# A change to a kernel

A Trainium2 kernel in raw Bass. Each change is traced through the code before it is run; then its result is given, and at the end why.

## The inputs

From the reference program:

~~~python
D_MODEL = 1024
BATCH = 1
SEQ = 512
DEPTH = 2
DEC_BATCH = 8
DEC_SEQ = 4
PAST_LEN = 1024
PAGE_SIZE = 128
R_HEADS = 4
R_DK = 128
R_DV = 256
R_CHUNK = 128
R_QK = R_HEADS * R_DK
R_V = R_HEADS * R_DV
M_HEADS = 8
M_DH = 64
M_W = M_HEADS * M_DH
M_BLOCK = 256
M_TOPK = 3
M_QBLOCK = 128
ROPE_THETA = 10000.0
D_FF = -(-8 * D_MODEL // (3 * 256)) * 256
IN_WIDTH = 2 * R_QK + 2 * R_V + 3 * M_W + 2 * D_MODEL
NORM_EPS = 1e-6
kernel_name = "hybrid_retention_moba_decoder_step"
_drawn_inputs = setup_inputs
def setup_inputs(seed: int = 0) -> dict:
    key = jax.random.key(seed)
    ks = jax.random.split(key, 18)
    f32 = jnp.float32
    n_pages = PAST_LEN // PAGE_SIZE
    n_pool = (DEC_BATCH * n_pages * 5) // 4
    def nrm(k, shape, scale):
        return jax.random.normal(k, shape, f32) * scale
    perm = jax.random.permutation(ks[5], n_pool)[: DEC_BATCH * n_pages]
    return {
        "x_prompt": nrm(ks[0], (BATCH, SEQ, D_MODEL), 1.0),
        "x_sample": nrm(ks[1], (DEC_BATCH, DEC_SEQ, D_MODEL), 1.0),
        "cache_k": nrm(ks[2], (DEPTH, n_pool, PAGE_SIZE, M_HEADS, M_DH), 1.0),
        "cache_v": nrm(ks[3], (DEPTH, n_pool, PAGE_SIZE, M_HEADS, M_DH), 1.0),
        "state_ret": nrm(ks[4], (DEPTH, DEC_BATCH, R_HEADS, R_DK, R_DV), 1.0),
        "page_table": perm.reshape(DEC_BATCH, n_pages).astype(jnp.int32),
        "g_mix": 1.0 + nrm(ks[6], (DEPTH, D_MODEL), 0.02),
        "w_in": nrm(ks[7], (DEPTH, D_MODEL, IN_WIDTH), D_MODEL ** -0.5),
        "w_br_ret": nrm(ks[8], (DEPTH, R_V, D_MODEL), R_V ** -0.5),
        "w_br_att": nrm(ks[9], (DEPTH, M_W, D_MODEL), M_W ** -0.5),
        "w_out": nrm(ks[10], (DEPTH, D_MODEL, D_MODEL), D_MODEL ** -0.5),
        "g_ffn": 1.0 + nrm(ks[11], (DEPTH, D_MODEL), 0.02),
        "w_gu": nrm(ks[12], (DEPTH, D_MODEL, 2 * D_FF), D_MODEL ** -0.5),
        "w_down": nrm(ks[13], (DEPTH, D_FF, D_MODEL), D_FF ** -0.5),
        "g_final": 1.0 + nrm(ks[14], (D_MODEL,), 0.02),
    }
def setup_inputs(seed=0):
    import zlib
    import numpy as np
    out = dict(_drawn_inputs(seed))
    spreads = {}
    factors = {'g_ffn': 2.758, 'g_final': 2.861}
    for name, (base, spread) in spreads.items():
        noise = np.random.default_rng([zlib.crc32(name.encode()), seed]).standard_normal(out[name].shape)
        drawn = base * np.exp(spread * noise) if base else spread * noise
        out[name] = __import__('jax').numpy.asarray(drawn.astype(out[name].dtype))
    for name, factor in factors.items():
        out[name] = (out[name] * factor).astype(out[name].dtype)
    return out
~~~

## The kernel

This version passes the check below. Parts that the changes do not touch are left out, as marked.

~~~python
from contextlib import ExitStack, contextmanager
import numpy as np
import concourse.bass as bass
from concourse import mybir
F32 = mybir.dt.float32
F32R = mybir.dt.float32r
I32 = mybir.dt.int32
ALU = mybir.AluOpType
ACT = mybir.ActivationFunctionType
AX = mybir.AxisListType.X
P = 128
D_MODEL, SEQ, DEPTH = 1024, 512, 2
DEC_B, DEC_L, PAST, PAGE = 8, 4, 1024, 128
# ... lines 14 to 18 left out
N = SEQ + NS
HALF = N // 2
# ... lines 21 to 29 left out
UC = 256
# ... lines 31 to 39 left out
PHASES = [("mqk", 4, 20), ("mv", 2, 10), ("rqk", 4, 20), ("rv", 4, 20), ("br_att", 8, 16), ("rg", 4, 8),
          ("br_ret", 8, 16), ("out", 4, 8), ("gu", 22, 44), ("down", 16, 8)]
U0, T0, _u, _t = {}, {}, 0, 1
for _n, _a, _b in PHASES:
    U0[_n], T0[_n] = _u, _t
# ... lines 45 to 47 left out
X0 = {"rg": KT, "br_ret": 2 * KT, "out": 3 * KT, "gu": 4 * KT, "down": 4 * KT + FT}
S0N = {"br_att": 0, "rg": KT, "br_ret": 2 * KT, "gu": 3 * KT}
V0N = {"rg": 0, "br_ret": KT, "gu": 2 * KT}
# ... lines 51 to 89 left out
    same = b[:, None] == b[None, :]
# ... lines 91 to 129 left out
def build(nc, x_prompt, x_sample, cache_k, cache_v, state_ret, page_table, g_mix, w_in, w_br_ret, w_br_att,
# ... lines 131 to 134 left out
    def at(name, shape, dt=F32, off=None):
# ... lines 136 to 148 left out
    XH, XL = at("XH", [P, KT, N], F32R), at("XL", [P, KT, N], F32R)
# ... lines 150 to 157 left out
    RSTDB = at("RSTDB", [P, N])
    EAOFF = top[0]
    assert EAOFF == TOP_RSTDB + 4 * N
    EA = at("EA", [P, 2, N])
# ... lines 162 to 170 left out
    XS = EA[:, 0, 0:512].rearrange("p (a c) -> p a c", a=2)
    RO1, RO2 = EA[:, 1, 0:256], EA[:, 1, 256:512]
    DIAG = EA[:].rearrange("p a n -> p (a n)")[:, 0:TT * P].rearrange("p (t c) -> p t c", t=TT)
# ... lines 174 to 197 left out
    GREG = R1 + 32 * N
# ... lines 199 to 201 left out
    RVS = at("RVS", [P, 256], F32, GREG + TT * 2048 + 16384)
# ... lines 203 to 209 left out
    KM = at("KM", [P, DEC_B, P], F32, GREG + 4096)
# ... lines 211 to 232 left out
    PS = ctx.enter_context(nc.psum_tensor("PS", [P, 8, 512], F32))
# ... lines 234 to 245 left out
    tile_done, tile_free = sem("tile_done"), sem("tile_free")
# ... lines 247 to 309 left out
        slot, before = (r - V_STEP) % 3, (r - V_STEP) // 3
# ... lines 311 to 348 left out
    def _(sp):
# ... lines 350 to 353 left out
        with sp.Fori(0, DEPTH) as lay:
# ... lines 355 to 397 left out
            run("rg", w_in, C_RG, 2)
            with sp.Fori(0, 4) as i:
                full(U0["br_ret"] + 2 * i, 0, w_in, KT, C_GR + i * UC)
                full(U0["br_ret"] + 2 * i + 1, 1, w_br_ret, KT, i * UC)
# ... lines 402 to 439 left out
    def _(pool):
# ... lines 441 to 443 left out
        pool.memset(SM[:, 87:88], 0.0).then_inc(tile_free, 3)
# ... lines 445 to 450 left out
        with pool.Fori(0, DEPTH) as lay:
# ... lines 452 to 455 left out
            hold(pool, tile_free, lay * NT + T0["rqk"] + 2)
# ... lines 457 to 486 left out
            for k in range(KT):
                hold(pool, x_lo, lay * NX + X0["br_ret"] + k + 1)
# ... lines 489 to 505 left out
    def _(pe):
        def square_sums(count, bank=4):
# ... lines 508 to 538 left out
        x, kk = (XH, XL), list(range(KT))
        with pe.Fori(0, DEPTH) as lay:
# ... lines 541 to 550 left out
            def first_tile(f):
# ... lines 552 to 558 left out
                pe.wait_ge(tile_free, lay * NT + T0["mqk"] + (max(2, f - 1) if f else 1))
# ... lines 560 to 562 left out
                for k in kk:
# ... lines 564 to 570 left out
            def token_part(name, f, ks):
# ... lines 572 to 577 left out
                if ks[0] == 0:
                    split_ready(U0[name] + u)
                    pe.wait_ge(tile_free, lay * NT + T0[name] + f + 1)
# ... lines 581 to 589 left out
            def feature_tile(tile, pair, slot, cols, c0, kts, rhs, first=True, final=True, part=None,
                             depth=4):
                wh = WH[:, slot, 0:len(kts) * cols].rearrange("p (k c) -> p k c", c=cols)
                wl = WL[:, slot, 0:len(kts) * cols].rearrange("p (k c) -> p k c", c=cols)
                hi, lo = rhs
                if first:
                    pe.wait_ge(tile_free, lay * NT + tile + 3 - depth)
                for i, k in enumerate(kts):
                    if part is not None and k not in part:
                        continue
                    for a, w, x in ((0, wh, hi), (1, wh, lo), (2, wl, hi)):
                        for h in range(2):
                            block = x[k] if isinstance(x, list) else x[:, k, :]
                            last = pe.matmul(PS[:, 2 * pair + h, 0:HALF], w[:, i, c0:c0 + P],
                                             block[:, h * HALF:(h + 1) * HALF],
                                             start=first and i == 0 and a == 0,
                                             stop=final and i == len(kts) - 1 and a == 2)
                if final:
                    last.then_inc(tile_done, 1)
                return last
            def unit2_late(u, slot, tile, rhs, x_at):
                split_ready(u)
                kk = range(KT)
                pe.wait_ge(x_lo, x_at - 2)
                feature_tile(tile, 2 * slot, slot, UC, 0, kk, rhs, final=False, part=kk[:6])
                feature_tile(tile + 1, 2 * slot + 1, slot, UC, P, kk, rhs, final=False, part=kk[:6])
                pe.wait_ge(x_lo, x_at)
                feature_tile(tile, 2 * slot, slot, UC, 0, kk, rhs, first=False, part=kk[6:])
                feature_tile(tile + 1, 2 * slot + 1, slot, UC, P, kk, rhs, first=False, part=kk[6:])
            def unit2(u, slot, tile, kts, rhs):
                split_ready(u)
                feature_tile(tile, 2 * slot, slot, UC, 0, kts, rhs)
                feature_tile(tile + 1, 2 * slot + 1, slot, UC, P, kts, rhs)
# ... lines 623 to 647 left out
            def sample_kv(j):
                if j == 3:
                    pe.wait_ge(tile_free, lay * NT + T0["rqk"] + 2)
# ... lines 651 to 683 left out
            def attend(s):
# ... lines 685 to 690 left out
                elif t == 0:
                    pe.wait_ge(tile_free, lay * NT + T0["rqk"] + 4)
# ... lines 693 to 703 left out
            token_part("rqk", 0, kk)
            for s in range(16):
                if s + 2 < 16:
                    scores(s + 2)
                if s == 3:
                    token_part("rqk", 1, kk[6:])
                if s:
                    attend(s - 1)
                if s == 1:
                    pe.wait_ge(tile_free, lay * NT + T0["rqk"] + 3)
                    token_part("rqk", 1, kk[:3])
                if s == 2:
                    token_part("rqk", 1, kk[3:6])
                if s == 15:
                    pe.wait_ge(s_exp, lay * 16 + 15)
                    token_part("rqk", 2, kk)
# ... lines 720 to 758 left out
            for q in range(NG * N_PAGES):
                if q == N_PAGES:
                    for f in range(N_PAGES + 3, N_PAGES + 5):
                        token_part("rqk", f, kk)
                if q + 1 < NG * N_PAGES:
                    turn_keys(q + 1, (0, 1))
                if q + 1 < NG * N_PAGES:
                    token_part("rqk", filler(q), kk[:4])
                    turn_keys(q + 1, (2, 3))
                    token_part("rqk", filler(q), kk[4:])
# ... lines 769 to 803 left out
            for g in range(NG):
                for p in range(N_PAGES):
                    for f in value_tiles(g, p):
                        token_part("rv", f, kk)
# ... lines 808 to 811 left out
                        to_columns(0)
            pe.wait_ge(rot_free, lay * 40 + 42)
            pe.wait_ge(tile_free, lay * NT + T0["br_att"] + 2)
            transposes([rows_of(RQ, j) for j in range(4)] + [key_rows(j) for j in range(4)], 8, ((6, 7), (2, 3)),
                       sample_rkv)
            def inner(c):
                if c:
                    pe.wait_ge(in_masked, lay * 5 + c)
                for h in range(R_HEADS):
                    last = pe.matmul(PS[:, 4, h * P:(h + 1) * P], RTT[:, 4 + h, c * P:(c + 1) * P],
                                     RTT[:, h, c * P:(c + 1) * P], start=True, stop=True)
                last.then_inc(in_done, 1)
            def outs(c):
                pe.wait_ge(in_masked, lay * 5 + c + 1)
                if c:
                    pe.wait_ge(st_ready, lay * 4 + c)
                    pe.wait_ge(ot_act, lay * 5 + c)
                    pe.wait_ge(ot_dve, lay * 5 + c)
                for h in range(R_HEADS):
                    last = pe.matmul(out_bank(h), IND[:, h * P:(h + 1) * P], RV[:, c, h * 256:(h + 1) * 256],
                                     start=True, stop=c == 0)
                    if c:
                        last = pe.matmul(out_bank(h), QD[:, h * P:(h + 1) * P], ST[:, h, :], start=False, stop=True)
                last.then_inc(o_done, 1)
            def states(c):
                pe.wait_ge(kd_ready, lay * 5 + c + 2)
                for h in range(R_HEADS):
                    last = pe.matmul(PS[:, 2 + h // 2, (h % 2) * 256:(h % 2 + 1) * 256],
                                     RK[:, c, h * P:(h + 1) * P], RV[:, c, h * 256:(h + 1) * 256],
                                     start=True, stop=True)
                last.then_inc(st_done, 1)
            def turn(c):
                pe.wait_ge(o_scaled, lay * 5 + c + 1)
                for j in range(8):
                    last = pe.transpose(PS[:, 5 + j // 4, (j % 4) * P:(j % 4 + 1) * P], RV[:, c, j * P:(j + 1) * P], IDENT)
                last.then_inc(ot_done, 1)
            inner(0)
            for c in range(4):
                tile = T0["br_att"] + 4 * c
                split_ready(U0["br_att"] + 2 * c)
                if c == 0:
                    pe.wait_ge(kd_ready, lay * 5 + 1)
                    pe.wait_ge(rvs_ready, lay + 1)
                feature_tile(tile, 0, 0, UC, 0, kk, x, depth=1)
                if c == 0:
                    pe.wait_ge(mos_lo, lay * 2 + 2)
                outs(c)
                feature_tile(tile + 1, 0, 0, UC, P, kk, x, depth=1)
                states(c)
                split_ready(U0["br_att"] + 2 * c + 1)
                feature_tile(tile + 2, 0, 1, UC, 0, kk[:4], (MOH, MOL), depth=1)
                if c < 3:
                    inner(c + 1)
                feature_tile(tile + 3, 0, 1, UC, P, kk[:4], (MOH, MOL), depth=1)
                turn(c)
            for h in range(R_HEADS):
                last = pe.matmul(PS[32 * h:32 * h + 32, 4, 0:NS], RTT[:, 4 + h, SEQ:N], RTT[:, h, SEQ:N],
                                 start=True, stop=True)
            last.then_inc(in_done, 1)
            split_ready(U0["rg"])
            feature_tile(T0["rg"], 0, 0, UC, 0, kk, x, depth=1)
            pe.wait_ge(ot_act, lay * 5 + 4)
            pe.wait_ge(ot_dve, lay * 5 + 4)
            pe.wait_ge(in_masked, lay * 5 + 5)
            pe.wait_ge(qm_ready, lay + 1)
            pe.wait_ge(st_ready, lay * 4 + 4)
            pe.wait_ge(kd_ready, lay * 5 + 5)
            pe.wait_ge(km_ready, lay + 1)
            for b in range(DEC_B):
                pe.wait_ge(s0_in[b % 4], (lay * 2 + b // 4 + 1) * 16)
                if b:
                    pe.wait_ge(sn_ready, lay * 8 + b)
                for h in range(R_HEADS):
                    last = pe.matmul(PS[32 * h:32 * h + 32, 5, 0:256], QM[:, h, b * 32:(b + 1) * 32],
                                     S0[:, b % 4, h, :], start=b == 0, stop=b == DEC_B - 1)
                if b == 0:
                    for h in range(R_HEADS):
                        r = slice(NS * h, NS * h + NS)
                        pe.matmul(PS[r, 5, 0:256], IND[r, 0:NS], RVS[r, :], start=False, stop=False)
                if b == DEC_B - 1:
                    last.then_inc(so_done, 1)
                for h in range(R_HEADS):
                    r = slice(NS * h, NS * h + NS)
                    last = pe.matmul(PS[:, (2, 3, 4, 6)[h], 0:256], KM[r, b, :], RVS[r, :], start=True, stop=True)
                last.then_inc(ss_done, 1)
                if b + 1 < DEC_B:
                    if b % 2:
                        split_ready(U0["rg"] + (b + 1) // 2)
                    feature_tile(T0["rg"] + b + 1, 0, (b + 1) // 2 % 2, UC, (b + 1) % 2 * P, kk, x, depth=1)
            split_ready(U0["br_ret"])
            feature_tile(T0["br_ret"], 0, 0, UC, 0, kk, x, depth=1)
            pe.wait_ge(sn_ready, lay * 8 + 8)
            pe.wait_ge(o_scaled, lay * 5 + 5)
            for j in range(2):
                last = pe.transpose(PS[:, 4 + j, 0:P], QM[:, 0, j * P:(j + 1) * P], IDENT)
            last.then_inc(ot_done, 1)
            feature_tile(T0["br_ret"] + 1, 1, 0, UC, P, kk, x)
            pe.wait_ge(tile_free, lay * NT + T0["br_ret"] + 2)
            pe.wait_ge(ot_act, lay * 5 + 5)
            pe.wait_ge(ot_dve, lay * 5 + 5)
            pe.wait_ge(x_lo, lay * NX + X0["rg"] + KT)
            unit2(U0["br_ret"] + 1, 1, T0["br_ret"] + 2, kk, (ROH, ROL))
            with pe.Fori(1, 4) as i:
                unit2(U0["br_ret"] + 2 * i, 0, T0["br_ret"] + 4 * i, kk, x)
                unit2(U0["br_ret"] + 2 * i + 1, 1, T0["br_ret"] + 4 * i + 2, kk, (ROH, ROL))
            for j in range(2):
                if j == 0:
                    unit2_late(U0["out"], 0, T0["out"], (MH, ML), lay * NX + X0["br_ret"] + KT)
                else:
                    unit2(U0["out"] + j, j, T0["out"] + 2 * j, kk, (MH, ML))
            with pe.Fori(1, 2) as i:
                for j in range(2):
                    unit2(U0["out"] + 2 * i + j, j, T0["out"] + 4 * i + 2 * j, kk, (MH, ML))
            unit2_late(U0["gu"], 0, T0["gu"], x, lay * NX + X0["out"] + KT)
            square_sums(2 * lay + 2, 6)
            split_ready(U0["gu"] + 1)
            feature_tile(T0["gu"] + 2, 2, 1, UC, 0, kk, x, final=False, part=kk[:5])
            spread(2 * lay + 2, (6, 7))
            feature_tile(T0["gu"] + 2, 2, 1, UC, 0, kk, x, first=False, part=kk[5:])
            pe.wait_ge(rt_taken, 2 * lay + 2)
            feature_tile(T0["gu"] + 3, 3, 1, UC, P, kk, x)
            with pe.Fori(1, NC // 2) as i:
                for j in range(2):
                    unit2(U0["gu"] + 2 * i + j, j, T0["gu"] + 4 * i + 2 * j, kk, x)
            def seven(f, j):
                at_c, s = w_chunks(j), f - NC
                c_bank, a_bank, f_bank = 4 * j, 4 * j + 1, 4 * j + 2
                a_hi, a_lo = a_part(f, j, 0), a_part(f, j, 1)
                t1, t2 = (0, 1) if j else (1, 0)
                def a_chunk(name):
                    return a_hi[:, at_c[name] - 1, :], a_lo[:, at_c[name] - 1, :]
                def t_chunk(pair, n):
                    return pair(f, 0)[:, n, :], pair(f, 1)[:, n, :]
                def product(q, w, bank, n, start=False):
                    if isinstance(f, int) and f == NC:
                        pe.wait_ge(q_lo, lay * 7 + n)
                    wh, wl = (v.rearrange("p (k c) -> p k c", c=P) for v in w)
                    for k in range(HK):
                        for m, (a, b) in enumerate(((wh, q[0]), (wh, q[1]), (wl, q[0]))):
                            last = pe.matmul(PS[:, bank, 0:HALF], a[:, k, :], b[:, k, :],
                                             start=start and k == m == 0, stop=k == HK - 1 and m == 2,
                                             skip_group_check=not start)
                    return last
                def copies(n):
                    pe.wait_ge(copied, lay * (4 * NSU) + 4 * s + n)
                pe.wait_ge(la_ready, lay * NSU + s + 1)
                pe.wait_ge(tile_free, lay * NT + 2 * f + T0["gu"])
                product(Q11, a_chunk("11"), a_bank, 1, start=True).then_inc(prod, 1)
                pe.wait_ge(l12_ready, lay * NSU + s + 1)
                product(QS1, t_chunk(t12, t1), f_bank, 2, start=True).then_inc(prod, 1)
                copies(1)
                product(QS2, t_chunk(t12, t2), a_bank, 3).then_inc(prod, 1)
                product(Q12, a_chunk("21"), c_bank, 4).then_inc(prod, 1)
                pe.wait_ge(lo_ready, lay * NU + f + (U0["gu"] + 3))
                copies(3)
                product(QS3, t_chunk(t34, 0), a_bank, 5).then_inc(prod, 1)
                product(QS4, a_chunk("22"), f_bank, 6).then_inc(prod, 1)
                copies(4)
                product(Q22, t_chunk(t34, 1), a_bank, 7).then_inc(tile_done, 2)
            seven(NC, 0)
            seven(NC + 1, 1)
            seven(NC + 2, 0)
            seven(NC + 3, 1)
            with pe.Fori(NC // 2 + 2, FT // 2) as i:
                for j in range(2):
                    seven(2 * i + j, j)
            def down_pair(i, depth):
                for m in range(2):
                    for j in range(2):
                        u, tile = U0["down"] + 4 * i + 2 * m + j, T0["down"] + 2 * i + m
                        split_ready(u)
                        pe.wait_ge(x_lo, lay * NX + (X0["gu"] + (FT // 2 if j == 0 else FT)))
                        last = feature_tile(tile, m, j, P, 0, range(11 * j, 11 * j + 11), (HIDDEN_HI, HIDDEN_LO),
                                            j == 0, j == 1, depth=depth)
# ... lines 986 to 990 left out
        pe.wait_ge(tile_free, DEPTH * NT + 3)
# ... lines 992 to 1003 left out
    def _(act):
# ... lines 1005 to 1030 left out
        with act.Fori(0, DEPTH) as lay:
# ... lines 1032 to 1041 left out
            def value_tile(name, f, dst, bank):
                u, t = row_tile(name, f)
                act.wait_ge(tile_done, lay * NT + T0[name] + f + 1)
                act.activation(dst[:, u * UC:(u + 1) * UC], PS[:, bank, 0:UC],
                               ACT.Copy, scale=RT[:, t:t + 1]).then_inc(tile_free, 1)
            def to_rotate(f):
# ... lines 1048 to 1051 left out
                act.activation(XS[:, f % 2, :], PS[:, bank, cols], ACT.Copy,
                               scale=(RT if u < 2 else RTK)[:, t:t + 1]).then_inc(tile_free, 1)
            for u in range(4):
# ... lines 1055 to 1057 left out
                for f in range(u * TT, (u + 1) * TT):
# ... lines 1059 to 1061 left out
                    act.activation(XS[:, f % 2, :], PS[:, first_bank(f), 0:UC], ACT.Copy,
                                   scale=RT[:, t:t + 1]).then_inc(tile_free, 1)
# ... lines 1064 to 1160 left out
            def sample_value(f):
                h = f // TT
                act.wait_ge(tile_done, lay * NT + T0["rv"] + f + 1)
                act.activation(RVP[:, h // 2, h % 2 * UC:(h % 2 + 1) * UC], PS[:, row_bank("rv", f)[0], 0:UC],
                               ACT.Copy, scale=RT[:, TT - 1:TT]).then_inc(tile_free, 1)
# ... lines 1166 to 1185 left out
            for j in range(0, 8, 2):
# ... lines 1187 to 1189 left out
                if j == 4:
                    act.wait_ge(rs_done, lay + 1)
                    act.activation(RVS[:], PS[:, 1, 0:UC], ACT.Copy).then_inc(rvs_ready, 1)
# ... lines 1193 to 1210 left out
            def sig(tile, dst, src, e):
                act.wait_ge(tile_free, lay * NT + tile + 3)
                act.activation(EB[:, dst, :], EA[:, src, :], ACT.Sigmoid).then_inc(sig_done, 1)
# ... lines 1214 to 1222 left out
            def gate_tile(k):
                sig(k + T0["rg"], k % 2, k % 2, k)
                act.wait_ge(val_ready, lay * NVAL + k + (V0N["rg"] + 1))
                act.activation(ROH[:, k, 0:SEQ], ROT[:, k, 0:SEQ], ACT.Copy).then_inc(hi_val, 1)
            ahead("rg", 0, 0, 2)
            for b in range(DEC_B):
                gate_tile(b)
                if b in (1, 3, 5):
                    ahead("rg", (b + 1) // 4, (b + 1) // 2 % 2, 2)
# ... lines 1232 to 1235 left out
            ahead("br_ret", 0, 0, 2)
# ... lines 1237 to 1242 left out
            def branch_ret(i):
                for j in range(2):
                    if not (isinstance(i, int) and j == 0):
                        ahead("br_ret", i, j, 2)
                    for m in range(2):
                        if j == 0:
                            sig(4 * i + (T0["br_ret"] + m), m, m, 0)
                        else:
                            hold(act, val_ready, lay * NVAL + 2 * i + (V0N["br_ret"] + m + 1))
# ... lines 1252 to 1256 left out
            with act.Fori(0, 2) as i:
                for j in range(2):
                    ahead("out", i, j, 2)
                    for m in range(2):
                        k = 4 * i + (2 * j + m)
                        x_parts(bass.ds(k, 1), bass.ds(8 * lay + k + 16, 1),
                                (tile_free, lay * NT + k + (T0["out"] + 3)), (2 * lay + 1) * KT + k)
            def gu(i, j):
                sig(4 * i + (2 * j + T0["gu"]), 0, 0, 0)
                hold(act, val_ready, lay * NVAL + 2 * i + (V0N["gu"] + j + 1))
                act.activation(AH[:, bass.ds(2 * i + j, 1), :], EA[:, 1:2, :], ACT.Copy).then_inc(hi_val, 1)
# ... lines 1268 to 1306 left out
            def hidden_high(f):
                hold(act, val_ready, lay * NVAL + f + (V0N["gu"] + 1))
                dst = HIDDEN_HI[f].unsqueeze(1) if isinstance(f, int) else AH[:, bass.ds(f, 1), :]
                act.activation(dst, EA[:, 1:2, :], ACT.Copy).then_inc(hi_val, 1)
# ... lines 1311 to 1371 left out
            def down(i, m):
# ... lines 1373 to 1375 left out
                x_parts(bass.ds(k, 1), bass.ds(24 * lay + k + 8, 1),
                        (tile_free, lay * NT + k + (T0["down"] + 3)), (2 * lay + 2) * KT + k)
# ... lines 1378 to 1386 left out
    def _(dve):
        own = Order(dve, dve_own)
        pair = [PS[:, 2 * p:2 * p + 2, 0:HALF] for p in range(4)]
        def halves(a):
            return a.rearrange("p (h c) -> p h c", h=2)
        RB = halves(RSTDB[:])
        def variance(count, bank=4):
            dve.wait_ge(nsum, count)
            dve.tensor_scalar(VAR, PS[:, bank, 0:TT], 1.0 / D_MODEL, EPS, ALU.mult, ALU.add).then_inc(nvar, 1)
# ... lines 1396 to 1403 left out
        def low_x(m, gcol, hi, squared):
# ... lines 1405 to 1409 left out
            dve.tensor_tensor(EB[:, 1, :], EB[:, 1, :], EB[:, 0, :], ALU.add).then_inc(sq_added, 1)
# ... lines 1411 to 1413 left out
        dve.tensor_reduce(STK, IDENT.rearrange("p (j c) -> p c j", c=NS), AX, ALU.add).then_inc(stk_ready, 1)
# ... lines 1415 to 1436 left out
        with dve.Fori(0, DEPTH) as lay:
# ... lines 1438 to 1442 left out
            def half_split(u, slot, part):
                dve.wait_ge(hi_ready, lay * NU + u + 1)
                c = slice(part * 4 * UC, (part + 1) * 4 * UC)
                ins = dve.tensor_tensor(WL[:, slot, c], RAW[:, slot, c], WH[:, slot, c].bitcast(F32), ALU.subtract)
                if part == 1:
                    ins.then_inc(lo_ready, 1)
            def ahead(name, i, j, n=8 * UC):
                split(2 * i + (U0[name] + j + 1), (j + 1) % 2, n)
            def rotate(src, dst, cos, sin, n, heads, pairs, before):
# ... lines 1452 to 1465 left out
                dve.tensor_tensor(d[1], b1, b2, ALU.add).then_inc(rot_free, 1)
# ... lines 1467 to 1478 left out
            for u in range(4):
# ... lines 1480 to 1482 left out
                for f in range(u * TT, (u + 1) * TT):
                    t = row_tile("mqk", f)[1]
                    dve.wait_ge(tile_free, lay * NT + T0["mqk"] + f + 3)
# ... lines 1486 to 1503 left out
            def row_max(s):
# ... lines 1505 to 1507 left out
                own.mark(dve.tensor_tensor(d, d, cl("causal").unsqueeze(1).to_broadcast([P, 2, P]), ALU.add))
# ... lines 1509 to 1532 left out
            def select(g):
# ... lines 1534 to 1536 left out
                own.mark(dve.tensor_tensor(mine, mine, cl("own")[:, g * NS:(g + 1) * NS], ALU.add))
                own.mark(dve.tensor_reduce(BS, blocks, AX, ALU.add))
# ... lines 1539 to 1550 left out
                own.mark(dve.tensor_tensor(BM[:, 0:4], BM[:, 0:4], PEN, ALU.add))
# ... lines 1552 to 1556 left out
                dve.tensor_scalar(BIAS[:, 0:4], PEN, BIAS[:, 4:5], None, ALU.add).then_inc(sel_ready, 1)
            def inverse_sum(g):
                dve.wait_ge(e_done, lay * 2 + g + 1)
                own.mark(dve.tensor_reduce(SRI[:, g:g + 1], ES, AX, ALU.add))
# ... lines 1561 to 1577 left out
            def rotated(f):
                u, t = row_tile("rqk", f)
                dve.wait_ge(tile_free, lay * NT + T0["rqk"] + f + 3)
# ... lines 1581 to 1615 left out
            split_at("rv", 2)
            sample_probs_turned(1)
            own_head(0)
            split_at("rv", 3)
            attended_sample(0)
            split_at("br_att", 0)
            own_head(1)
            for j in range(1, 8, 2):
                dve.wait_ge(tr_done, lay * 16 + 8 + j + 1)
                dve.tensor_copy(RTT[:, j, 0:SEQ], PS[:, 2, :])
                dve.tensor_copy(RTT[:, j, SEQ:N], PS[:, 3, 0:NS]).then_inc(tr_dve, 1)
                if j == 3:
                    dve.wait_ge(rs_done, lay + 1)
                    dve.tensor_scalar(RKS[:], PS[:, 0, 0:P], cl("kdecs"), None, ALU.mult).then_inc(kd_ready, 1)
            attended_sample(1)
            for t in range(TT - 1):
                k = RK[:, t, :].rearrange("p (h c) -> p h c", c=P)
                dve.tensor_tensor(k, k, cl("kdec").unsqueeze(2).to_broadcast([P, 4, P]), ALU.mult).then_inc(kd_ready, 1)
            dve.wait_ge(tr_act, lay * 8 + 8)
            dve.wait_ge(tr_dve, lay * 8 + 8)
            def decayed(c):
                dve.wait_ge(o_done, lay * 4 + c)
                dve.tensor_tensor(QD.rearrange("p (h c) -> p h c", c=P), RTT[:, 0:4, c * P:(c + 1) * P],
                                  cl("qdt").rearrange("p (h c) -> p h c", c=P), ALU.mult)
            def masked(c):
                dve.wait_ge(in_done, lay * 5 + c + 1)
                dve.tensor_tensor(IND, PS[:, 4, :], cl("dect"), ALU.mult).then_inc(in_masked, 1)
            def variances(c, k):
                dve.wait_ge(ssq_ready, lay * 5 + c + 1)
                dve.tensor_scalar(RMS[:, 0:k], SSQ[:, 0:k], 1.0 / R_DV, EPS, ALU.mult, ALU.add).then_inc(var_ready, 1)
            def out_turned(c):
                dve.wait_ge(ot_done, lay * 5 + c + 1)
                dve.tensor_copy(ROT[:, 4:8, c * P:(c + 1) * P], PS[:, 6, :].rearrange("p (k c) -> p k c", c=P))\
                    .then_inc(ot_dve, 1)
            def done(tile):
                dve.wait_ge(tile_done, lay * NT + tile + 1)
            def scaled(tile, p, dst):
                done(tile)
                dve.tensor_tensor(halves(dst), pair[p], RB, ALU.mult).then_inc(tile_free, 1)
            def branch_att(c, m):
                tile = T0["br_att"] + 4 * c + 2 + m
                dve.wait_ge(sig_done, lay * NSIG + 2 * c + (S0N["br_att"] + m + 1))
                done(tile)
                dve.tensor_tensor(halves(G1[:, 2 * c + m, :]), pair[0], halves(EB[:, m, :]), ALU.mult).then_inc(tile_free, 1)
            def new_state(c):
                dve.wait_ge(st_done, lay * 4 + c + 1)
                if c == 0:
                    dve.tensor_copy(ST[:].rearrange("p (a b) c -> p a (b c)", a=2), PS[:, 2:4, :]).then_inc(st_ready, 1)
                else:
                    dve.wait_ge(st_ready, lay * 4 + c)
                    for h in range(R_HEADS):
                        last = dve.scalar_tensor_tensor(
                            out=ST[:, h, :], in0=ST[:, h, :], scalar=G_CHUNK[h],
                            in1=PS[:, 2 + h // 2, (h % 2) * 256:(h % 2 + 1) * 256], op0=ALU.mult, op1=ALU.add)
                    last.then_inc(st_ready, 1)
            masked(0)
            dve.wait_ge(xt_kept, lay * 16 + 16)
            for c in range(4):
                tile = T0["br_att"] + 4 * c
                ahead("br_att", c, 0, 4 * UC)
                scaled(tile, 0, EA[:, 0, :])
                if c < 3:
                    decayed(c + 1)
                variances(c, R_HEADS)
                scaled(tile + 1, 0, EA[:, 1, :])
                new_state(c)
                branch_att(c, 0)
                if c < 3:
                    masked(c + 1)
                ahead("br_att", c, 1)
                branch_att(c, 1)
                out_turned(c)
            own.mark(dve.memset(QM[:], 0.0))
            own.wait()
            dve.tensor_tensor(diag(QM, 0), RTT[:, 0:4, SEQ:N].rearrange("p h (b q) -> p h b q", q=DEC_L),
                              cl("qds").rearrange("p (h b q) -> p h b q", h=4, q=DEC_L), ALU.mult).then_inc(qm_ready, 1)
            dve.wait_ge(in_done, lay * 5 + 5)
            dve.tensor_tensor(IND[:, 0:NS], PS[:, 4, 0:NS], cl("decs"), ALU.mult).then_inc(in_masked, 1)
            dve.wait_ge(kd_ready, lay * 5 + 5)
            dve.tensor_tensor(KM[:], RKS[:].unsqueeze(1).to_broadcast([P, DEC_B, P]),
                              cl("seqm").unsqueeze(2).to_broadcast([P, DEC_B, P]), ALU.mult).then_inc(km_ready, 1)
            def gate_scaled(k):
                done(k + T0["rg"])
                dve.tensor_tensor(halves(EA[:, k % 2, :]), pair[0], RB, ALU.mult).then_inc(tile_free, 1)
            def gated(k):
                m = k % 2
                dve.wait_ge(sig_done, lay * NSIG + k + (S0N["rg"] + 1))
                own.mark(dve.tensor_tensor(EA[:, m, :], EA[:, m, :], EB[:, m, :], ALU.mult))
                own.wait()
                own.mark(dve.tensor_copy(SGATE[:, k, :], EA[:, m, SEQ:N]))
                dve.tensor_tensor(ROT[:, k, 0:SEQ], EA[:, m, 0:SEQ], ROT[:, k, 0:SEQ], ALU.mult).then_inc(val_ready, 1)
            def low_gated(k):
                dve.wait_ge(hi_val, lay * NX + X0["rg"] + k + 1)
                dve.tensor_tensor(ROL[:, k, 0:SEQ], ROT[:, k, 0:SEQ], ROH[:, k, 0:SEQ].bitcast(F32), ALU.subtract)
            half_split(U0["rg"] + 1, 1, 0)
            for b in range(DEC_B):
                gate_scaled(b)
                dve.wait_ge(ss_done, lay * 8 + b + 1)
                for h in range(R_HEADS):
                    last = dve.scalar_tensor_tensor(
                        out=S0[:, b % 4, h, :], in0=S0[:, b % 4, h, :], scalar=G_STEP[h],
                        in1=PS[:, (2, 3, 4, 6)[h], 0:256], op0=ALU.mult, op1=ALU.add)
                last.then_inc(sn_ready, 1)
                gated(b)
                if b == DEC_B - 1:
                    variances(4, 1)
                elif b % 2 == 0:
                    half_split(U0["rg"] + b // 2 + 1, (b // 2 + 1) % 2, 1)
                else:
                    half_split(U0["rg"] + b // 2 + 2, b // 2 % 2, 0)
                if b:
                    low_gated(b - 1)
            low_gated(7)
            ahead("br_ret", 0, 0)
            dve.wait_ge(ot_done, lay * 5 + 5)
            dve.tensor_copy(ROT[:, 1:8:2, SEQ:N], PS[:, 5, 0:P].rearrange("p (h c) -> p h c", c=NS)).then_inc(ot_dve, 1)
            dve.wait_ge(ot_act, lay * 5 + 5)
            dve.wait_ge(ot_dve, lay * 5 + 5)
            own.wait()
            dve.tensor_tensor(ROT[:, :, SEQ:N], ROT[:, :, SEQ:N], SGATE[:], ALU.mult).then_inc(rot_gated, 1)
            dve.wait_ge(st_out, lay * 16 + 16)
            dve.wait_ge(hi_rot, lay + 1)
            dve.tensor_tensor(ROL[:, :, SEQ:N], ROT[:, :, SEQ:N], ROH[:, :, SEQ:N].bitcast(F32), ALU.subtract)\
                .then_inc(x_lo, KT)
            for b in range(4):
                dve.wait_ge(sn_out[b], lay * 32 + 32)
            dve.wait_ge(x_lo, lay * NX + X0["rg"] + KT)
            def branch_ret(i):
                for j in range(2):
                    if not (isinstance(i, int) and i == j == 0):
                        ahead("br_ret", i, j)
                    for m in range(2):
                        tile = 4 * i + (T0["br_ret"] + 2 * j + m)
                        if j == 0:
                            scaled(tile, m, EA[:, m, :])
                        else:
                            dve.wait_ge(sig_done, lay * NSIG + 2 * i + (S0N["br_ret"] + m + 1))
                            done(tile)
                            dve.tensor_tensor(halves(EA[:, m, :]), pair[2 + m], halves(EB[:, m, :]), ALU.mult)\
                                .then_inc(tile_free, 1)
                            hold(dve, tile_free, lay * NT + tile + 3)
                            k = bass.ds(2 * i + m, 1)
                            dve.tensor_tensor(G1[:, k, :], G1[:, k, :], EA[:, m:m + 1, :], ALU.add).then_inc(val_ready, 1)
                            hold(dve, hi_val, lay * NX + 2 * i + (X0["br_ret"] + m + 1))
                            dve.tensor_tensor(ML[:, k, :], G1[:, k, :], MH[:, k, :].bitcast(F32),
                                              ALU.subtract).then_inc(x_lo, 1)
            branch_ret(0)
            with own.loop(3, 0) as i:
                branch_ret(i + 1)
            def residual(tile, p, k, gcol, hi, squared, back=None):
                done(tile)
                if back is not None:
                    dve.wait_ge(*back)
                x = XT[:, bass.ds(k, 1), :]
                v = x.rearrange("p o (h c) -> p (o h) c", h=2)
                dve.tensor_tensor(v, v, pair[p], ALU.add).then_inc(tile_free, 1)
                dve.wait_ge(tile_free, lay * NT + tile + 3)
                low_x(bass.ds(k, 1), bass.ds(gcol, 1), hi, squared)
            own.mark(dve.memset(EB[:, 1, :], 0.0))
            own.hold()
            with own.loop(2, 0) as i:
                for j in range(2):
                    ahead("out", i, j)
                    for m in range(2):
                        k = 4 * i + (2 * j + m)
                        residual(k + T0["out"], 2 * j + m, k, 8 * lay + k + 16, lay * NX + k + (X0["out"] + 1),
                                 (2 * lay + 1) * KT + k, (xt_back[2 * j + m], lay * 32 + i * 16 + 16))
            def gu(f, after_gate=None, after_value=None):
                tile, j = 2 * f + T0["gu"], f % 2
                scaled(tile, 2 * j, EA[:, 0, :])
                if after_gate is not None:
                    after_gate()
                dve.wait_ge(sig_done, lay * NSIG + f + (S0N["gu"] + 1))
                own.mark(dve.tensor_tensor(EB[:, 0, :], EB[:, 0, :], EA[:, 0, :], ALU.mult))
                scaled(tile + 1, 2 * j + 1, EA[:, 1, :])
                own.wait()
                dve.wait_ge(tile_free, lay * NT + tile + 4)
                dve.tensor_tensor(EA[:, 1, :], EA[:, 1, :], EB[:, 0, :], ALU.mult).then_inc(val_ready, 1)
                if after_value is not None:
                    after_value()
                hidden_low(f)
            def hidden_low(f):
                dve.wait_ge(hi_val, lay * NX + f + (X0["gu"] + 1))
                if isinstance(f, int):
                    hi, lo = HIDDEN_HI[f].unsqueeze(1), HIDDEN_LO[f].unsqueeze(1)
                else:
                    hi, lo = AH[:, bass.ds(f, 1), :], AL[:, bass.ds(f, 1), :]
                dve.tensor_tensor(lo, EA[:, 1:2, :], hi.bitcast(F32), ALU.subtract).then_inc(x_lo, 1)
            def quad_sum(dst, a, b, op):
                dve.tensor_tensor(dst, a, b, op).then_inc(sf_ready, 1)
            def quad_low(n, q, src):
                dve.wait_ge(q_hi, lay * 7 + n)
                dve.tensor_tensor(q[1][:], src, q[0][:].bitcast(F32), ALU.subtract).then_inc(q_lo, 1)
# ... lines 1809 to 1812 left out
            def w_sums(f, j):
# ... lines 1814 to 1821 left out
                dve.tensor_tensor(b22, b22, b11, ALU.add).then_inc(w_sum, 1)
# ... lines 1823 to 1830 left out
            def up_sum(f, j):
# ... lines 1832 to 1836 left out
                dve.tensor_tensor(halves(EA[:, 1, :]), halves(EB[:, 1, :]), pair[2 * j + 1], ALU.subtract)
            def gate_mul(f, j):
                dve.wait_ge(sig_done, lay * NSIG + f + (S0N["gu"] + 1))
                dve.tensor_tensor(halves(EB[:, 0, :]), pair[2 * j], halves(EB[:, 0, :]), ALU.mult).then_inc(tile_free, 2)
            def gated_up(f):
                dve.wait_ge(tile_free, lay * NT + 2 * f + (T0["gu"] + 4))
                dve.tensor_tensor(EA[:, 1, :], EA[:, 1, :], EB[:, 0, :], ALU.mult).then_inc(val_ready, 1)
# ... lines 1844 to 1870 left out
            def first_sum():
                dve.wait_ge(xf_ready, lay + 1)
                quad_sum(SF[:, 0], xa(1, 0), xa(1, 1), ALU.add)
# ... lines 1874 to 1949 left out
~~~

## The check

Each version is built for the chip and then run in the instruction-level simulator with its race detector on. The run must end, and the outputs must be finite and agree with the reference within bounds. A version can fail by a data race, a semaphore race, a deadlock, NaN or inf, wrong values, a read of memory that it has not written, or a refusal by the build. The simulator fills memory that was never written with NaN and refuses most reads of bytes that still belong to an earlier tile.

## Change 1, to the kernel above

~~~diff
--- before.py
+++ after.py
@@ -892,14 +892,14 @@
                     last.then_inc(so_done, 1)
                 for h in range(R_HEADS):
                     r = slice(NS * h, NS * h + NS)
-                    last = pe.matmul(PS[:, (2, 3, 4, 6)[h], 0:256], KM[r, b, :], RVS[r, :], start=True, stop=True)
+                    last = pe.matmul(PS[:, 2 + h // 2, (h % 2) * 256:(h % 2 + 1) * 256], KM[r, b, :], RVS[r, :], start=True, stop=True)
                 last.then_inc(ss_done, 1)
                 if b + 1 < DEC_B:
                     if b % 2:
                         split_ready(U0["rg"] + (b + 1) // 2)
-                    feature_tile(T0["rg"] + b + 1, 0, (b + 1) // 2 % 2, UC, (b + 1) % 2 * P, kk, x, depth=1)
+                    feature_tile(T0["rg"] + b + 1, 0 if b % 2 else 3, (b + 1) // 2 % 2, UC, (b + 1) % 2 * P, kk, x, depth=2)
             split_ready(U0["br_ret"])
-            feature_tile(T0["br_ret"], 0, 0, UC, 0, kk, x, depth=1)
+            feature_tile(T0["br_ret"], 0, 0, UC, 0, kk, x, depth=2)
             pe.wait_ge(sn_ready, lay * 8 + 8)
             pe.wait_ge(o_scaled, lay * 5 + 5)
             for j in range(2):
@@ -1696,7 +1696,7 @@
                               cl("seqm").unsqueeze(2).to_broadcast([P, DEC_B, P]), ALU.mult).then_inc(km_ready, 1)
             def gate_scaled(k):
                 done(k + T0["rg"])
-                dve.tensor_tensor(halves(EA[:, k % 2, :]), pair[0], RB, ALU.mult).then_inc(tile_free, 1)
+                dve.tensor_tensor(halves(EA[:, k % 2, :]), pair[k % 2 * 3], RB, ALU.mult).then_inc(tile_free, 1)
             def gated(k):
                 m = k % 2
                 dve.wait_ge(sig_done, lay * NSIG + k + (S0N["rg"] + 1))
@@ -1714,7 +1714,7 @@
                 for h in range(R_HEADS):
                     last = dve.scalar_tensor_tensor(
                         out=S0[:, b % 4, h, :], in0=S0[:, b % 4, h, :], scalar=G_STEP[h],
-                        in1=PS[:, (2, 3, 4, 6)[h], 0:256], op0=ALU.mult, op1=ALU.add)
+                        in1=PS[:, 2 + h // 2, (h % 2) * 256:(h % 2 + 1) * 256], op0=ALU.mult, op1=ALU.add)
                 last.then_inc(sn_ready, 1)
                 gated(b)
                 if b == DEC_B - 1:
~~~

### Trace

1. The hunks, in order.
 - PE, state products: the output for head h moves from bank (2,3,4,6)[h] to bank 2 + h//2, column half h%2.
 - PE, gate tile b+1: pair 0 always becomes pair 0 for odd b and pair 3 for even b; depth 1 becomes 2. The first `br_ret` tile keeps pair 0, with depth 2.
 - DVE, `gate_scaled`: reads `pair[k % 2 * 3]`.
 - DVE, `S0` update: reads the new state banks.
 No semaphore, SBUF buffer or shape changes.

2. Do the gate tile's writer and reader name the same pair? At b=0, PE writes tile 1 to pair 3 and DVE reads `pair[3]` for k=1. At b=1, tile 2 uses pair 0 and k=2 reads pair 0. At b=6, tile 7 uses pair 3. `rg` tile 0 and `br_ret` tile 0 stay on pair 0, and `scaled(tile, m, ...)` reads pair 0 for m=0. They agree.

3. Does depth 2 protect reuse? `pe.wait_ge(tile_free, lay * NT + tile + 3 - depth)` waits for tile+1. `sig` waits for tile+3 as the mark that a tile is freed, so tile+1 means tile-2 is freed. That is the previous user of the same pair: tile 2 waits for tile 0, tile 7 for tile 5, and `br_ret` tile 0 (eighth in sequence) for `rg` tile 6. In this stretch only DVE's `gate_scaled` increments `tile_free`, in tile order. Closed.

4. What did banks 6 and 7 hold before tile 1? `turn(3)` writes banks 5 and 6. `out_turned` reads bank 6, and PE waits `ot_dve` >= lay*5+4 before the loop. The definition of `out_bank` is left out; `turn(3)` already waits `o_scaled` >= lay*5+4 for the scaled outputs. No unprotected access is visible. Afterwards `br_ret` tile 3 takes pair 3; `pe.wait_ge(tile_free, lay * NT + T0["br_ret"] + 2)` requires `rg` tile 7 to be freed first.

5. Can running ahead overwrite weight slots? DVE at b=1 splits unit 2 into slot 0 after `done` of tile 1, the last reader of unit 0. At b=3, unit 3 enters slot 1 after tile 3. At b=5, `br_ret` unit 0 enters slot 0 after tile 5. For progress, PE at b=3 needs unit 2's second half, which DVE issues in its b=2 trip after `ss_done` 3 and tile 2, both already issued by PE. No cycle and no early overwrite.

6. Are the state banks ordered between engines? At b=0, `st_ready` >= lay*4+4 covers the old contents of banks 2 and 3. At b=4, PE waits `sn_ready` >= lay*8+4, so DVE has read trip 3. After b=7, `sn_ready` >= lay*8+8 precedes `br_ret` tile 1 on pair 1. PE against DVE is closed. Operands stay legal: 256 fp32 columns at 0 or 256 fit one bank. A second `start=True` clears bits rather than data, and nothing accumulates on the first half.

7. Are the four PE writes ordered among themselves? The rows are `r = slice(NS * h, NS * h + NS)`. The output `PS[32 * h:32 * h + 32, 4, 0:NS]` receives NS rows, and `IND[r, 0:NS]` lands on the 32-row bands, so NS = 32. Hence `KM[r, b, :]` and `RVS[r, :]` contract over partitions 0–31, 32–63, 64–95 and 96–127: four different row tiles, each writing all 128 output partitions.
 At b=0, h=0 writes bank 2 columns 0:256 from row tile 0, and h=1 immediately writes bank 2 columns 256:512 from row tile 32. Heads 2 and 3 do the same in bank 3. No wait stands between them; only the last has `ss_done`.
 The Trainium skill's tensor engine page says matmuls in distinct row groups run concurrently, starts about 4 ns apart. Its PSUM page says different row tiles may not access one bank at the same time, with software responsible, and that such writes into one bank and quadrant raise a collision. Disjoint columns do not help. In-order completion is not exclusion either.

8. Does `states(c)` show the layout to be safe? It uses the same bank formula, but its operands `RK[:, c, ...]` span all 128 partitions, so there is one full-height row tile. The sample outputs in bank 5 from `IND[r, 0:NS]` use different row tiles but go to different quadrants `PS[r, 5, ...]`. Neither covers step 7. The former four banks kept the row tiles apart.

9. Pair alternation, depth and slot reuse hold. The fault is step 7: it occurs in the first sample trip of layer 0, on every schedule, because the two matmuls are adjacent on PE. Forecast: a PSUM bank conflict between row tiles, reported as a race before any value is compared. The remaining doubt is whether the simulator models overlap between row tiles.

Verdict before the run: it fails with a data race (chance of passing: 20 in 100).

### Result

The version failed with a data race.

~~~text
PsumBankConflict: PSUM bank conflict (core 0): PE WRITE(PS) and the earlier PE WRITE(PS) both use PSUM bank 2, partitions 0-31, and nothing orders them: the earlier instruction is PE instruction #3163 and engine PE is only synchronized with PE instructions through #3106. PSUM collision: two Tensor Engine matmuls from different row tiles (stationary operands at SBUF partitions 0 and 32, tiling mode 32x128) write the same PSUM bank quadrant (partitions 0-127 and 0-127) without ordering. The PE array runs different row tiles of one tiling mode concurrently; on trn2 this is NRT error 1004 (PSUM_COLLISION) at 4 or more fp32 columns per matmul and silently wrong sums at 1-2 columns.
Prior Instruction I-8209 :  PE Matmult out=[dt.float32@PS_set+1024:[[4096, 128], [1, 256]]] in=[dt.float32@RVS_97_set:[[256, 32], [1, 256]], dt.float32@KM_106_set:[[1024, 32], [1, 128]]] start_tensor_calc=True stop_tensor_calc=True tile_size=(32, 128) tile_position=(0, 0) 
Current Instruction I-8210 :  PE Matmult out=[dt.float32@PS_set+1280:[[4096, 128], [1, 256]]] in=[dt.float32@RVS_97_set+8192:[[256, 32], [1, 256]], dt.float32@KM_106_set+32768:[[1024, 32], [1, 128]]] start_tensor_calc=True stop_tensor_calc=True tile_size=(32, 128) tile_position=(32, 0) 
~~~

## Trying a fix

Step 7 found this. PE #3163 is its head 0 product (SBUF partition 0, `PS_set+1024`, bank 2); the current I-8210 is head 1 (partition 32, `PS_set+1280`, same bank). PE is synchronized only through #3106. The repair supplies a completion wait between row tiles sharing banks 2 or 3.

~~~diff
--- before.py
+++ after.py
@@ -245,4 +245,5 @@
     hi_ready, lo_ready, half_done = sem("hi_ready"), sem("lo_ready"), sem("half_done")
     tile_done, tile_free = sem("tile_done"), sem("tile_free")
+    ss_half = sem("ss_half")
     rot_free = sem("rot_free")
     dve_own = sem("dve_own")
@@ -891,7 +892,11 @@
                 if b == DEC_B - 1:
                     last.then_inc(so_done, 1)
-                for h in range(R_HEADS):
+                for h in (0, 2, 1, 3):
                     r = slice(NS * h, NS * h + NS)
+                    if h == 1:
+                        pe.wait_ge(ss_half, lay * 8 + b + 1)
                     last = pe.matmul(PS[:, 2 + h // 2, (h % 2) * 256:(h % 2 + 1) * 256], KM[r, b, :], RVS[r, :], start=True, stop=True)
+                    if h == 2:
+                        last.then_inc(ss_half, 1)
                 last.then_inc(ss_done, 1)
                 if b + 1 < DEC_B:
~~~

Heads 0 and 2 use separate banks and complete before heads 1 and 3 start. `ss_half` rises once a trip, eight a layer, matching `lay * 8 + b + 1`; its producer precedes its wait, so no cycle arises. `sn_ready` separates trips, and `ss_done` keeps its count. The risks are one more semaphore, the left-out helper `sem`, and a hidden fault in the pair 3 tiles, whose earlier use of bank 7 is likely covered by `o_scaled`. Chance of passing: 85 in 100.

The patched version passed the check.

The pass confirms that one completion wait between heads 0 and 2 and heads 1 and 3 cures the fault with the packed banks, pair 3 and depth 2 kept; the patched version was not run on a chip. It gives up the overlap between those two groups of heads and takes one more semaphore. The forecast guessed at left-out lines for bank 7 and for `sem`; the run raised nothing there. No run tested a hunk alone.

## Why change 1 failed

The Trainium skill's PSUM page gives the rule, and the message repeats it: different row tiles may not write one bank and quadrant at the same time, and disjoint columns do not help. Before the change, `(2, 3, 4, 6)[h]` gave each row tile its own bank. A chip would be harmed too: the page measured error 1004 at 4 or more fp32 columns per matmul, and these matmuls write 256.

The trace in hindsight. The forecast was right. Step 7 decided it, and step 8 rightly cleared `states(c)`. Step 4 rested partly on the left-out definition of `out_bank`, as it said, and step 5 does not trace the left-out lines of the high split. The result settles the doubt in step 9: the simulator does report unordered writes from different row tiles. That run stopped at the conflict, so it did not test the alternation to pair 3 with depth 2. The patched version keeps both and passed, which agrees with steps 2 to 5.

To carry over. When PSUM outputs are packed two to a bank, check the partitions of each matmul's stationary operand: matmuls from different row tiles of one tiling mode need different banks or quadrants, or an ordering between them, even when their columns are disjoint and one queue issues both.
